# A change to a kernel

A Trainium2 kernel in Tile for eight cores. Each change is traced through the code before it is run; then its result is given, and at the end why.

## The inputs

From the reference program:

~~~python
D_MODEL = 1024
BATCH = 1
SEQ = 512
DEPTH = 1
D_MIX = D_MODEL
D_ATTN = D_MIX // 2
N_ATTN_HEADS = 8
HEAD_DIM = D_ATTN // N_ATTN_HEADS
D_CONV = D_MIX - D_ATTN
CONV_WIDTH = 31
Q_BLOCK = 128
D_IN_PROJ = 3 * D_ATTN + N_ATTN_HEADS + 2 * D_CONV
N_KEYS = 128
N_EXPERTS = N_KEYS * N_KEYS
PEER_HEADS = 8
PEER_QUERY_DIM = 256
PEER_HALF = PEER_QUERY_DIM // 2
PEER_TOPK = 16
PEER_CHUNK = 128
D_PLE = 256
EPS = 1e-6
LN_EPS = 1e-5
kernel_name = "hymba_fox_conformer_peer_layer"
_drawn_inputs = setup_float32
def setup_float32(seed: int = 0) -> dict:
    key = jax.random.key(0)
    ks = jax.random.split(key, 24)
    f32 = jnp.float32
    nrm = lambda k, shape, sc: jax.random.normal(k, shape, f32) * sc
    gain = lambda k, shape: 1.0 + 0.05 * jax.random.normal(k, shape, f32)
    L = DEPTH
    return {
        "x": nrm(ks[0], (BATCH, SEQ, D_MODEL), 1.0),
        "p": nrm(ks[1], (DEPTH, BATCH, SEQ, D_PLE), 1.0),
        "ln_mix": gain(ks[2], (L, D_MODEL)),
        "w_in": nrm(ks[3], (L, D_MODEL, D_IN_PROJ), D_MODEL ** -0.5),
        "b_fgate": 2.0 + 0.5 * jax.random.normal(ks[4], (L, N_ATTN_HEADS), f32),
        "q_norm": gain(ks[5], (L, HEAD_DIM)),
        "k_norm": gain(ks[6], (L, HEAD_DIM)),
        "conv_w": nrm(ks[7], (L, CONV_WIDTH, 1, D_CONV), CONV_WIDTH ** -0.5),
        "conv_b": nrm(ks[8], (L, D_CONV), 0.02),
        "conv_ln_g": gain(ks[9], (L, D_CONV)),
        "conv_ln_b": nrm(ks[10], (L, D_CONV), 0.02),
        "attn_out_norm": gain(ks[11], (L, D_ATTN)),
        "conv_out_norm": gain(ks[12], (L, D_CONV)),
        "w_out": nrm(ks[13], (L, D_MIX, D_MODEL), D_MIX ** -0.5),
        "ln_ffn": gain(ks[14], (L, D_MODEL)),
        "w_peer_q": nrm(ks[15], (L, D_MODEL, PEER_HEADS * PEER_QUERY_DIM), D_MODEL ** -0.5),
        "sub_keys1": nrm(ks[16], (L, N_KEYS, PEER_HALF), PEER_HALF ** -0.5),
        "sub_keys2": nrm(ks[17], (L, N_KEYS, PEER_HALF), PEER_HALF ** -0.5),
        "expert_u": nrm(ks[18], (L, N_EXPERTS, D_MODEL), D_MODEL ** -0.5),
        "expert_v": nrm(ks[19], (L, N_EXPERTS, D_MODEL), PEER_HEADS ** -0.5),
        "ln_pl": gain(ks[20], (L, D_MODEL)),
        "w_pl_gate": nrm(ks[21], (L, D_MODEL, D_MODEL), D_MODEL ** -0.5),
        "w_pl_proj": nrm(ks[22], (L, D_PLE, D_MODEL), D_PLE ** -0.5),
    }
def setup_float32(seed=0):
    import zlib
    import numpy as np
    out = dict(_drawn_inputs(seed))
    spreads = {}
    factors = {'conv_ln_b': 3.472, 'ln_pl': 8.0}
    for name, (base, spread) in spreads.items():
        noise = np.random.default_rng([zlib.crc32(name.encode()), seed]).standard_normal(out[name].shape)
        drawn = base * np.exp(spread * noise) if base else spread * noise
        out[name] = __import__('jax').numpy.asarray(drawn.astype(out[name].dtype))
    for name, factor in factors.items():
        out[name] = (out[name] * factor).astype(out[name].dtype)
    return out
def setup_inputs():
    return {k: jnp.asarray(v).astype(jnp.bfloat16) for k, v in setup_float32(0).items()}
~~~

## The kernel

This version passes the check below. Parts that the changes do not touch are left out, as marked.

~~~python
import numpy as np
import ml_dtypes
import concourse.bass as bass
import concourse.tile as tile
from concourse import mybir
F32 = mybir.dt.float32
BF = mybir.dt.bfloat16
I32 = mybir.dt.int32
AF = mybir.ActivationFunctionType
OP = mybir.AluOpType
AX = mybir.AxisListType
PSUM = bass.MemoryType.PSUM
GROUPS = [list(range(8))]
ALL = ("core_a", "core_b", "hbm")
def input_shard_spec():
    return {
        "b_fgate": (None, ALL),
        "conv_w": (None, None, None, ALL),
        "conv_b": (None, ALL),
        "expert_u": (None, ALL, None),
        "expert_v": (None, ALL, None),
    }
def bc(ap, axis, n):
    u = ap.unsqueeze(axis)
    shape = list(u.shape)
    shape[axis] = n
# ... lines 27 to 33 stand in the diff
    out = outs[0]
# ... lines 35 to 41 stand in the diff
                          mybir.DependencyInfo(mybir.DependencyClass.Sync, mybir.DependencyReason.DATA), reason="order")
        return inst
    def behind(inst, dep):
        tc.add_manual_dep(inst.ins, dep.ins.name,
                          mybir.DependencyInfo(mybir.DependencyClass.NoSync, mybir.DependencyReason.DATA), reason="order")
        return inst
    sb = tc.alloc_tile_pool(name="sb", bufs=1)
    wk = tc.alloc_tile_pool(name="wk", bufs=2)
    wk1 = tc.alloc_tile_pool(name="wk1", bufs=1)
    pa = tc.alloc_tile_pool(name="pa", bufs=4, space=PSUM)
    pb = tc.alloc_tile_pool(name="pb", bufs=4, space=PSUM)
    placed = []
    def t_(shape, dt, name, a=None, b=None):
        a, b = LIFE.get(name, (0, 5)) if a is None else (a, b)
        size = int(np.prod(shape[1:])) * (4 if dt in (F32, I32) else 2)
        size = -(-size // 64) * 64
        off = 0
        for lo, hi in sorted((lo, hi) for lo, hi, pa_, pb_ in placed if pa_ <= b and a <= pb_):
            if off + size <= lo:
                break
            off = max(off, hi)
        placed.append((off, off + size, a, b))
        return sb.tile(list(shape), dt, name=name, offset=off)
    def PA(shape=(128, 512), dt=F32):
        return pa.tile(list(shape), dt, name="pa_t", tag="pa")
# ... lines 67 to 74 stand in the diff
        for p in range(128):
# ... lines 76 to 83 stand in the diff
        np.ones((128, 128)),
        (p_[None, :] % 16 == p_[:, None] % 16) * 1.0,
    ], 1).astype(np.float32)
    code = np.zeros(NC_, np.int32)
    for a0, na, nb, off in SEGS:
        for a in range(na):
# ... lines 90 to 137 stand in the diff
    with nc.allow_non_contiguous_dma(reason="conv bias"):
        cbias_b = t_((64, 1), BF, "cbias_b")
        G.dma_start(cbias_b[:], ins["conv_b"].rearrange("a c -> c a"))
    xo = t_((64, 1024), BF, "xo")
    po = t_((64, 256), BF, "po")
    pin = ins["p"][0, 0]
    for i in range(4):
        G.dma_start(xo[i * 16:(i + 1) * 16, :], x[bass.ds(pid * 16 + i * 128, 16), :])
        G.dma_start(po[i * 16:(i + 1) * 16, :], pin[bass.ds(pid * 16 + i * 128, 16), :])
    UT = t_((128, 8, 2048), BF, "UT")
    eu = ins["expert_u"][0]
    k12T = t_((128, 2, 128), BF, "k12T")
    iota_i = t_((128, 4, 128), I32, "iota_i")
    G.iota(iota_i[:], [[0, 4], [1, 128]], base=0, channel_multiplier=0)
    iotam = t_((128, 128, 16), BF, "iotam")
    G.iota(iotam[:], [[1, 128], [0, 16]], base=0, channel_multiplier=0, allow_small_or_imprecise_dtypes=True)
    wq = t_((128, 8, 2048), BF, "wq")
    wq_d = ins["w_peer_q"][0].rearrange("(c p) n -> p c n", p=128)
    def warm(n):
        wps = PB((128, 512))
        for _ in range(n):
# ... lines 159 to 165 stand in the diff
    V.memset(mhalf[:], -0.5)
    one = t_((128, 1), F32, "one")
    V.memset(one[:], 1.0)
    uT = t_((128, 544), BF, "uT")
    V.memset(uT[:], 0.0)
    qkn = t_((128, 4, 2, 72), BF, "qkn")
# ... lines 172 to 313 stand in the diff
    pTs = [t_((128, 512), BF, "pT%d" % i) for i in range(4)]
# ... lines 315 to 325 stand in the diff
        T.matmul(sp[:, 0:W], qaT[:, i * 128:(i + 1) * 128], kaT[:, 0:W], start=True, stop=False)
        T.matmul(sp[:, W - 128:W], ident, neg, start=False, stop=True)
        V.tensor_reduce(nm[:, i:i + 1], sp[:, 0:W], AX.X, OP.max, negate=True)
        S.activation(pes[i][:, 0:W], sp[:, 0:W], AF.Exp, bias=nm[:, i:i + 1], accum_out=sm[:, i:i + 1])
    def a_t(i):
        tp = PB((128, 512), BF)
        for kb in range(i + 1):
            T.transpose(tp[:, kb * 128:(kb + 1) * 128], pes[i][:, kb * 128:(kb + 1) * 128], ident)
        V.tensor_copy(pTs[i][:, 0:(i + 1) * 128], tp[:, 0:(i + 1) * 128])
    def a_v(i):
        op = PB((128, 64))
        for kb in range(i + 1):
            T.matmul(op[:], pTs[i][:, kb * 128:(kb + 1) * 128], vn[:, kb, :], start=(kb == 0), stop=(kb == i))
        sps[i] = op
# ... lines 340 to 367 stand in the diff
            (recv,) = cc.sems
            inc = cc.remote_dma_broadcast_einops(dst, src, remote_sem=recv, **kw)
            cc.wait_inc(recv, inc, acquire=[dst])
    yrc = t_((128, 4, 64), BF, "yrc")
    exch(yrc[:].rearrange("p i c -> p (i c)"), ysc[:].rearrange("p i c -> p (i c)"), "e1c", rearrange="R (S j) c -> S (R j) c")
    a_v(2)
    a_o(2)
    a_t(3)
    a_v(3)
    a_o(3)
    yra = t_((128, 4, 64), BF, "yra")
    exch(yra[:].rearrange("p i c -> p (i c)"), ysa[:].rearrange("p i c -> p (i c)"), "e1a", rearrange="R (S j) c -> S (R j) c")
    hp = PA((128, 8, 64))
    for n in range(8):
        T.matmul(hp[:, n, :], xo[:, n * 128:(n + 1) * 128], ident[0:64, 0:64], start=(n == 0), stop=False)
    hn_ps = PA((128, 2, 256))
    for g in range(2):
        for q in range(4):
            T.matmul(hn_ps[32 * q:32 * q + 32, g, :], ident[0:64, 32 * g:32 * g + 32], xo[:, q * 256:(q + 1) * 256],
                     start=(g == 0), stop=False)
    sqc = t_((128, 4, 64), F32, "sqc")
# ... lines 389 to 395 stand in the diff
    stp = PB((128, 2, 4))
    T.matmul(stp[:].rearrange("p a i -> p (a i)"), selm, st[:].rearrange("p a i -> p (a i)"), start=True, stop=True)
    mo = t_((128, 2, 4), F32, "mo")
    V.tensor_scalar(mo[:], stp[:], 1.0 / 512, None, OP.mult)
    rv = t_((128, 4), F32, "rv")
    mu2 = t_((128, 4), F32, "mu2")
    V.tensor_tensor(mu2[:], mo[:, 1, :], mo[:, 1, :], OP.mult)
    V.tensor_tensor(mu2[:], mo[:, 0, :], mu2[:], OP.subtract)
    V.tensor_scalar(rv[:], mu2[:], 0.0, 1e-5, OP.max, OP.add)
    S.activation(rv[:], rv[:], AF.Ln)
    S.activation(rv[:], rv[:], AF.Exp, scale=-0.5)
    t0 = t_((128, 4, 64), F32, "t0")
    V.tensor_tensor(t0[:], yrc[:], bc(mo[:, 1, :], 2, 64), OP.subtract)
    S.activation(sqa[:], yra[:], AF.Square)
    V.tensor_tensor(t0[:], t0[:], bc(rv[:], 2, 64), OP.mult)
    V.tensor_tensor(t0[:], t0[:], bc(gains[:, 2, :], 1, 4), OP.mult)
    V.tensor_tensor(t0[:], t0[:], bc(gains[:, 3, :], 1, 4), OP.add)
    e0 = t_((128, 4, 64), F32, "e0")
    V.tensor_scalar(e0[:], t0[:], -1.0, 40.0, OP.mult, OP.min)
    S.activation(e0[:], e0[:], AF.Exp)
    S.activation(e0[:], e0[:], AF.Ln, bias=one[:])
    S.activation(e0[:], e0[:], AF.Exp, scale=-1.0)
    s1 = t_((128, 4), F32, "s1")
    V.tensor_reduce(s1[:], sqa[:], AX.X, OP.add)
    sp1 = PB((128, 4))
    T.matmul(sp1[:], selm, s1[:], start=True, stop=True)
    warm(4)
    ra = t_((128, 4), F32, "ra")
    S.activation(ra[:], sp1[:], AF.Ln, bias=eps6[:], scale=1.0 / 512)
    S.activation(ra[:], ra[:], AF.Exp, scale=-0.5)
    V.tensor_tensor(t0[:], t0[:], e0[:], OP.mult)
    S.activation(e0[:], t0[:], AF.Square)
    yn = t_((128, 4, 128), BF, "yn")
    ta = t_((128, 4, 64), F32, "ta")
    V.tensor_tensor(ta[:], yra[:], bc(ra[:], 2, 64), OP.mult)
    s2 = t_((128, 4), F32, "s2")
    V.tensor_reduce(s2[:], e0[:], AX.X, OP.add)
    sp2 = PB((128, 4))
    T.matmul(sp2[:], selm, s2[:], start=True, stop=True)
    warm(3)
    rcv = t_((128, 4), F32, "rcv")
    S.activation(rcv[:], sp2[:], AF.Ln, bias=eps6[:], scale=1.0 / 512)
    S.activation(rcv[:], rcv[:], AF.Exp, scale=-0.5)
    V.tensor_tensor(t0[:], t0[:], bc(gains[:, 1, :], 1, 4), OP.mult)
    V.tensor_tensor(yn[:, :, 0:64], ta[:], bc(gains[:, 0, :], 1, 4), OP.mult)
    V.tensor_tensor(yn[:, :, 64:128], t0[:], bc(rcv[:], 2, 64), OP.mult)
    yT = t_((128, 8, 4, 16), BF, "yT")
    tp = PB((128, 4, 128), BF)
    for i in range(4):
        T.transpose(tp[:, i, :], yn[:, i, :], ident)
    V.tensor_copy(yT[:].rearrange("p r i j -> p i r j"), tp[:].rearrange("p i (r j) -> p i r j", r=8))
    for n in range(8):
        for R in range(8):
            T.matmul(hp[:, n, :], wo[:, R, n * 128:(n + 1) * 128], yT[:, R, :, :].rearrange("p i j -> p (i j)"),
                     start=False, stop=(R == 7 and n == 7))
    def h_nat(r0, r1):
        for R in range(r0, r1):
            for g in range(2):
                for q in range(4):
                    T.matmul(hn_ps[32 * q:32 * q + 32, g, :], yT[:, R, 2 * g:2 * g + 2, :].rearrange("p i j -> p (i j)"),
                             wo[:, R, q * 256:(q + 1) * 256], start=False, stop=(R == 7 and g == 1))
# ... lines 457 to 464 stand in the diff
    ssp = PB((128, 64))
    for n in range(8):
        T.matmul(ssp[:], ones_b, hsq[:, n, :], start=(n == 0), stop=(n == 7))
    h_nat(3, 8)
    rb = t_((128, 64), F32, "rb")
    S.activation(rb[:], ssp[:], AF.Ln, bias=eps6[:], scale=1.0 / 1024)
    S.activation(rb[:], rb[:], AF.Exp, scale=-0.5)
    S.preload_act_table_set("gelu_apprx_tanh_and_others")
    xn = t_((128, 8, 64), BF, "xn")
    V.tensor_tensor(xn[:], hg[:], bc(rb[:], 1, 8), OP.mult)
    V.tensor_copy(hT[:], hp[:])
    xall = t_((128, 8, 8, 64), BF, "xall")
    exch(xall[:].rearrange("p r c t -> p r (c t)"), xn[:].rearrange("p c t -> p (c t)"), "e2",
         repeat="R p f -> S p R f")
    hnat = t_((128, 2, 256), F32, "hnat")
# ... lines 480 to 486 stand in the diff
        qp = PB((128, 8, 64))
        for m in range(8):
            col = (hh * 8 + m) * 128
            for c in range(8):
                T.matmul(qp[:, m, :], wq[:, c, col:col + 128], xn[:, c, :], start=(c == 0), stop=(c == 7))
        for f in range(2):
            dstv = qT[:, f, :, hh * 4:(hh + 1) * 4, :].rearrange("p a h t -> p h a t")
            srcv = qp[:].rearrange("p (h f) (a t) -> p f h a t", f=2, a=2)[:, f]
            if f == 0:
                S.activation(dstv, srcv, AF.Copy)
            else:
                V.tensor_copy(dstv, srcv)
    vv = t_((128, 16, 1024), BF, "vv")
    ev = ins["expert_v"][0].rearrange("(e p) n -> p e n", p=128)
    for i in range(4):
        D.dma_start(vv[:, i * 4:(i + 1) * 4, :], ev[:, i * 4:(i + 1) * 4, :])
    wp = t_((128, 2, 1024), BF, "wp")
    D.dma_start(wp[:], ins["w_pl_proj"][0].rearrange("(c p) n -> p c n", p=128))
    wg = t_((128, 8, 1024), BF, "wg")
    D.dma_start(wg[:], ins["w_pl_gate"][0].rearrange("(c p) n -> p c n", p=128))
    ha = t_((128, 16, 4, 8, 16), BF, "ha")
    def u_block(e):
        up = PA((128, 8, 64))
        for c in range(8):
            T.matmul(up[:], UT[:, c, e * 128:(e + 1) * 128], xall[:, :, c, :], start=(c == 0), stop=(c == 7))
        S.activation(ha[:, e, :, :, :], up[:].rearrange("p r (i j) -> p i r j", i=4), AF.Gelu_apprx_tanh)
    s_all = []
    for a in range(2):
        s_ps = PB((128, 2, 2, 128))
        for f in range(2):
            for rr in range(2):
                T.matmul(s_ps[:, f, rr, :], qT[:, f, a, 4 * rr:4 * rr + 4, :].rearrange("p h t -> p (h t)"),
                         k12T[:, f, :], start=True, stop=True)
        s_all.append(s_ps)
    def topk_a(a):
        spk = wk1.tile([128, 4, 128], I32, name="spk")
        V.scalar_tensor_tensor(spk[:].rearrange("p f k -> p (f k)"),
                               s_all[a][:].bitcast(I32).rearrange("p f r k -> p (f r k)"), ~127,
                               iota_i[:].rearrange("p r k -> p (r k)"), OP.bitwise_and, OP.bitwise_or)
        spf = spk[:].bitcast(F32)
        v12 = wk.tile([128, 4, 16], F32, name="v12")
        sr = wk1.tile([128, 4, 128], F32, name="sr")
        for b in range(4):
            V.max(v12[:, b, 0:8], spf[:, b, :])
# ... lines 531 to 534 left out
        ii = wk.tile([128, 4, 16], I32, name="ii")
        ib = wk.tile([128, 4, 16], BF, name="ib")
        cand = wk.tile([128, 2, NC_], F32, name="cand")
        for n, (a0, na, nb, off) in enumerate(SEGS):
            V.tensor_tensor(cand[:, :, off:off + na * nb].rearrange("p r (a b) -> p r a b", a=na),
                            bc(v12[:, 0:2, a0:a0 + na], 3, nb), bc(v12[:, 2:4, 0:nb], 2, na), OP.add)
            if n == 0:
                V.tensor_scalar(ii[:], v12[:].bitcast(I32), 127, None, OP.bitwise_and)
        V.tensor_copy(ib[:], ii[:])
        candp = wk.tile([128, 2, NC_], I32, name="candp")
        V.scalar_tensor_tensor(candp[:].rearrange("p r k -> p (r k)"),
                               cand[:].bitcast(I32).rearrange("p r k -> p (r k)"), ~255,
                               cit[:], OP.bitwise_and, OP.bitwise_or)
        cpf = candp[:].bitcast(F32)
        kk = wk.tile([128, 2, 16], F32, name="kk")
        cr = wk.tile([128, 2, NC_], F32, name="cr")
# ... lines 551 to 557 left out
        abi = wk.tile([128, 2, 32], I32, name="abi")
        kki = kk[:].bitcast(I32).rearrange("p r k -> p (r k)")
        V.tensor_scalar(abi[:, 0, :], kki, 4, 15, OP.logical_shift_right, OP.bitwise_and)
        V.tensor_scalar(abi[:, 1, :], kki, 15, None, OP.bitwise_and)
        V.tensor_tensor(eg2[:], kk[:], bc(kk[:, :, 0], 2, 16), OP.subtract)
# ... lines 563 to 565 left out
    def topk_b(ib, abb, eg2):
        S.activation(eg2[:], eg2[:], AF.Tanh, scale=0.5)
        val = wk.tile([128, 3, 32], BF, name="val")
        oh = wk1.tile([128, 4, 16, 16], BF, name="oh")
        V.tensor_tensor(oh[:], bc(abb[:], 2, 16), bc(iota16, 1, 4), OP.is_equal)
        den = wk.tile([128, 2, 16], F32, name="den")
        V.tensor_scalar(den[:], eg2[:], -1.0, 1.0, OP.mult, OP.add)
        oh2 = wk1.tile([128, 4, 16, 16], BF, name="oh2")
        V.tensor_tensor(oh2[:], oh[:], bc(ib[:], 3, 16), OP.mult)
        V.reciprocal(den[:], den[:])
        with nc.allow_low_precision("exact small integers"):
            V.tensor_reduce(val[:, 0:2, :].rearrange("p f (r k) -> p (f r) k", r=2), oh2[:].rearrange("p b j k -> p b k j"), AX.X, OP.add)
        V.scalar_tensor_tensor(eg2[:], eg2[:], 1.0, den[:], OP.add, OP.mult)
        zs = wk.tile([128, 2], F32, name="zs")
        V.tensor_reduce(zs[:], eg2[:], AX.X, OP.add)
        V.reciprocal(zs[:], zs[:])
        V.tensor_tensor(val[:, 2, :].rearrange("p (r k) -> p r k", r=2), eg2[:], bc(zs[:], 2, 16), OP.mult)
# ... lines 583 to 586 left out
    def g_chunk(a, vT, ch, gsend):
        ts = slice(ch * 16, ch * 16 + 16)
        p1 = wk.tile([128, 128, 16], BF, name="p1")
        p2 = wk.tile([128, 128, 16], BF, name="p2")
        V.tensor_tensor(p2[:], iotam[:], bc(vT[:, 1, ts], 1, 128), OP.is_equal)
        V.tensor_tensor(p1[:], iotam[:], bc(vT[:, 0, ts], 1, 128), OP.is_equal)
        V.tensor_tensor(p1[:], p1[:], bc(vT[:, 2, ts], 1, 128), OP.mult)
        for q4 in range(4):
            gp = PB((128, 4, 128))
            for tt in range(4):
                k = q4 * 4 + tt
                T.matmul(gp[:, tt, :], p2[:, :, k], p1[:, :, k], start=True, stop=True)
            t0_ = ch * 16 + q4 * 4
            S.activation(gsend[:, :, :, t0_:t0_ + 4].rearrange("p c i t -> p t (c i)"), gp[:], AF.Copy)
    def g_send(a, gsend):
        gall = t_((128, 8, 16, 32), BF, "gall%d" % a)
        exch(gall[:].rearrange("p r i t -> p r (i t)"), gsend[:].rearrange("p s i t -> p s (i t)"), "e3%d" % a,
             rearrange="R p S f -> S p R f")
        galls.append(gall)
    def mul_tile(j):
        g = galls[j // 2][:].rearrange("p r e (i j) -> p i e r j", i=2)[:, j % 2]
        for e0_ in (0, 8):
            V.tensor_tensor(ha[:, e0_:e0_ + 8, j, :, :], ha[:, e0_:e0_ + 8, j, :, :], g[:, e0_:e0_ + 8], OP.mult)
    precv = t_((128, 4, 1024), BF, "precv")
    def v_half(j, half):
        c = half * 512
        psend = t_((128, 512), BF, "psendh%d" % half, 4.5, 5)
        ps = PA((128, 512))
        for e in range(16):
            T.matmul(ps[:], ha[:, e, j, :, :].rearrange("p r j -> p (r j)"), vv[:, e, c:c + 512],
                     start=(e == 0), stop=(e == 15))
        S.activation(psend[:, 0:256], ps[:, 0:256], AF.Copy)
        V.tensor_copy(psend[:, 256:512], ps[:, 256:512])
        exch(precv[:, j, c:c + 512], psend[:], "r%d%d" % (j, half), rearrange="R (S j) f -> S (R j) f")
    def v_tile(j):
        psend = wk.tile([128, 1024], BF, name="psend")
        ps0, ps1 = PA((128, 512)), PA((128, 512))
        for e in range(16):
            lw = ha[:, e, j, :, :].rearrange("p r j -> p (r j)")
            T.matmul(ps0[:], lw, vv[:, e, 0:512], start=(e == 0), stop=(e == 15))
            T.matmul(ps1[:], lw, vv[:, e, 512:1024], start=(e == 0), stop=(e == 15))
        S.activation(psend[:, 0:512], ps0[:], AF.Copy)
        V.tensor_copy(psend[:, 512:1024], ps1[:])
        exch(precv[:, j, :], psend[:], "r%d" % j, rearrange="R (S j) f -> S (R j) f")
    gsends = [t_((128, 8, 16, 32), BF, "gsend0")] * 2
# ... lines 632 to 657 left out
    ppT = t_((128, 2, 64), BF, "ppT")
    tp = PB((128, 2, 64), BF)
    for c in range(2):
        T.transpose(tp[:, c, :], po[:, c * 128:(c + 1) * 128], ident[0:64, 0:64])
    V.tensor_copy(ppT[:], tp[:])
# ... lines 663 to 665 left out
    pph = t_((128, 2, 256), F32, "pph")
    ppp = PB((128, 2, 256))
    for c in range(2):
        for g in range(2):
            for q in range(4):
                T.matmul(ppp[32 * q:32 * q + 32, g, :], ppT[:, c, 32 * g:32 * g + 32], wp[:, c, q * 256:(q + 1) * 256],
# ... lines 672 to 675 left out
    def tail_a(g):
# ... lines 677 to 689 left out
        h2T = t_((128, 8, 32), F32, "h2T%d" % g, 4.5, 5)
        h2g = t_((128, 8, 32), BF, "h2g%d" % g, 4.5, 5)
        h2s = t_((128, 8, 32), BF, "h2s%d" % g, 4.5, 5)
# ... lines 693 to 695 left out
        h2p = t_((128, 256), F32, "h2p%d" % g, 4.5, 5)
        V.tensor_tensor(h2p[:], hnat[:, g, :], pnat[:], OP.add)
        return h2g, h2s, h2p
    def tail_b(g, h2g, h2s, h2p, engs):
# ... lines 700 to 711 left out
        r2 = wk.tile([128, 1], F32, name="r2")
        V.tensor_scalar(r2[:], ss2[:], 4.0 / 1024, 4e-6, OP.mult, OP.add)
        G.tensor_tensor(r2[:], r2[:], mhalf[:], OP.pow)
        th = t_((128, 256), F32, "th%d" % g, 4.5, 5)
        S.activation(th[:], gps[:], AF.Tanh, scale=r2[:])
        V.tensor_tensor(th[:], th[:], pph[:, g, :], OP.mult)
        osend = t_((128, 256), BF, "osend%d" % g, 4.5, 5)
        V.tensor_tensor(osend[:], th[:], h2p[:], OP.add)
        oall = t_((128, 8, 256), BF, "oall%d" % g)
# ... lines 721 to 737 left out
~~~

## The check

Each version is built for the chip and then run in the instruction-level simulator with its race detector on. The run must end, and the outputs must be finite and agree with the reference within bounds. A version can fail by a data race, a semaphore race, a deadlock, NaN or inf, wrong values, a read of memory that it has not written, or a refusal by the build. The simulator fills memory that was never written with NaN and refuses most reads of bytes that still belong to an earlier tile. Tile gives a tile its slot at its first write; tiles of one tag take their slots in the order in which the code first writes them, while other ready work may be reordered; a deadlock over slots is found when the kernel is built.

## Change 1, to the kernel above

~~~diff
--- before.py
+++ after.py
@@ -27,7 +27,7 @@
     return u.to_broadcast(shape)
 SEGS = [(0, 1, 16, 0), (1, 1, 8, 16), (2, 2, 5, 24), (4, 4, 3, 34), (8, 8, 1, 46)]
 NC_ = 54
-LIFE = {'gmix_b': (0, 0), 'gmix': (0, 0), 'qkg': (0, 0), 'bfg': (0, 0), 'cwb': (0, 0), 'cbias_b': (0, 0), 'cbias': (0, 0), 'xT': (0, 0), 'win': (0, 0), 'xsq': (0, 0), 'zf': (0, 0), 'ms': (0, 0), 'r': (0, 0), 'sqk': (0, 0), 'ssk': (0, 0), 'epq': (0, 0), 'qkn': (0, 0), 'qt0': (0, 0), 'qkgain': (0, 0), 'vn': (0, 0), 'fl': (0, 0), 'bff': (0, 0), 'fa': (0, 0), 'lf': (0, 0), 'Fn': (0, 0), 'ag': (0, 0), 'eg': (0, 0), 'ud': (0, 0), 'qaT': (0, 0), 'kaT': (0, 0), 'uT': (0, 0), 'cwf': (0, 0), 'dw': (0, 0), 'cvT': (0, 0), 'ysend': (0, 1), 'gains': (0, 1), 'yrecv': (1, 1), 'sq': (1, 1), 'st': (1, 1), 'mo': (1, 1), 'ra': (1, 1), 'mu2': (1, 1), 'yn': (1, 1), 't0': (1, 1), 'e0': (1, 1), 'ta': (1, 1), 's2': (1, 1), 'rcv': (1, 1), 'hsq': (1, 1), 'rb': (1, 1), 'hg': (1, 1), 'wo': (0, 1), 'xo': (0, 1), 'po': (0, 4), 'wp': (2, 4), 'yT': (1, 1), 'pT2': (0, 0), 'xn': (1, 1.5), 'wq': (0, 1.5), 'UT': (0, 3), 'xall': (1, 3), 'k12T': (0, 5), 'qT': (1.5, 5), 'iotam': (0, 5), 'iota_i': (0, 5), 'cit': (0, 5), 'ha': (2, 5), 'vv': (2, 5), 'wg': (2, 5), 'precv': (3.5, 5), 'oall': (5, 5), 'h2p': (3.5, 5), 'h2T': (3.5, 5), 'h2g': (3.5, 5), 'h2s': (3.5, 5), 'r2': (3.5, 5), 'th': (3.5, 5), 'osend': (3.5, 5), 'hT': (1, 5), 'hnat': (1, 5), 'pph': (1, 5), 'xg': (0, 0), 'gsend0': (2, 4), 'gsend1': (2, 4), 'gall0': (2, 4), 'gall1': (2, 5), 'pe0': (0, 0), 'pe1': (0, 0), 'pe2': (0, 0), 'pe3': (0, 0), 'pT0': (0, 0), 'pT1': (0, 0), 'pT2_': (0, 0), 'pT3': (0, 0), 'nm': (0, 0), 'sm': (0, 0), 'rc': (0, 0), 'sqc': (1, 1), 'sqa': (1, 1), 'rv': (1, 1), 's1': (1, 1), 'ysa': (0, 1), 'ysc': (0, 1), 'yrc': (1, 1), 'yra': (1, 1), 'arrived': (1, 5), 'ppT': (4, 4), 'oall0': (4.5, 5), 'oall1': (4.5, 5)}
+LIFE = {'xT0': (0, 0), 'xT1': (0, 0), 'cwr': (0, 0), 'cst': (0, 1), 'g24': (0, 0), 'gcol': (0, 5), 'nr': (0, 0), 'sq64': (0, 0), 'gmix_b': (0, 0), 'gmix': (0, 0), 'qkg': (0, 0), 'bfg': (0, 0), 'cwb': (0, 0), 'cbias_b': (0, 0), 'cbias': (0, 0), 'xT': (0, 0), 'win': (0, 0), 'xsq': (0, 0), 'zf': (0, 0), 'ms': (0, 0), 'r': (0, 0), 'sqk': (0, 0), 'ssk': (0, 0), 'epq': (0, 0), 'qkn': (0, 0), 'qt0': (0, 0), 'qkgain': (0, 0), 'vn': (0, 0), 'fl': (0, 0), 'bff': (0, 0), 'fa': (0, 0), 'lf': (0, 0), 'Fn': (0, 0), 'ag': (0, 0), 'eg': (0, 0), 'ud': (0, 0), 'qaT': (0, 0), 'kaT': (0, 0), 'uT': (0, 0), 'cwf': (0, 0), 'dw': (0, 0), 'cvT': (0, 0), 'ysend': (0, 1), 'gains': (0, 1), 'yrecv': (1, 1), 'sq': (1, 1), 'st': (1, 1), 'mo': (1, 1), 'ra': (1, 1), 'mu2': (1, 1), 'yn': (1, 1), 't0': (1, 1), 'e0': (1, 1), 'ta': (1, 1), 's2': (1, 1), 'rcv': (1, 1), 'hsq': (1, 1), 'rb': (1, 1), 'hg': (1, 1), 'wo': (0, 1), 'xo': (0, 1), 'po': (0, 4), 'wp': (2, 4), 'yT': (1, 1), 'pT2': (0, 0), 'xn': (1, 1.5), 'wq': (0, 1.5), 'UT': (0, 3), 'xall': (1, 3), 'k12T': (0, 5), 'qT': (1.5, 5), 'iotam': (0, 5), 'iota_i': (0, 5), 'cit': (0, 5), 'ha': (2, 5), 'vv': (2, 5), 'wg': (2, 5), 'precv': (3.5, 5), 'oall': (5, 5), 'h2p': (3.5, 5), 'h2T': (3.5, 5), 'h2g': (3.5, 5), 'h2s': (3.5, 5), 'r2': (3.5, 5), 'th': (3.5, 5), 'osend': (3.5, 5), 'hT': (1, 5), 'hnat': (1, 5), 'pph': (1, 5), 'xg': (0, 0), 'gsend0': (2, 4), 'gsend1': (2, 4), 'gall0': (2, 4), 'gall1': (2, 5), 'pe0': (0, 0), 'pe1': (0, 0), 'pe2': (0, 0), 'pe3': (0, 0), 'pT0': (0, 0), 'pT1': (0, 0), 'pT2_': (0, 0), 'pT3': (0, 0), 'nm': (0, 0), 'sm': (0, 0), 'rc': (0, 0), 'sqc': (1, 1), 'sqa': (1, 1), 'rv': (1, 1), 's1': (1, 1), 'ysa': (0, 1), 'ysc': (0, 1), 'yrc': (1, 1), 'yra': (1, 1), 'arrived': (1, 5), 'ppT': (4, 4), 'oall0': (4.5, 5), 'oall1': (4.5, 5)}
 def kernel(tc: tile.TileContext, ins: dict, outs: list) -> None:
     nc = tc.nc
     V, S, G, T, D = nc.vector, nc.scalar, nc.gpsimd, nc.tensor, nc.sync
@@ -35,7 +35,6 @@
     ET = mybir.EngineType
     order = tc.manual_schedule(engines={ET.PE, ET.DVE, ET.Activation, ET.SP})
     order.__enter__()
-    S.preload_act_table_set("natural_log_exp_and_others")
     pid = G.partition_id()
     def after(inst, dep):
         tc.add_manual_dep(inst.ins, dep.ins.name,
@@ -67,8 +66,8 @@
     def PB(shape=(128, 512), dt=F32):
         return pb.tile(list(shape), dt, name="pb_t", tag="pb")
     p_ = np.arange(128)
+    csa = np.concatenate([np.eye(128), np.concatenate([np.eye(64), np.eye(64)], 0)], 1).astype(ml_dtypes.bfloat16)
     cols = []
-    cols.append(np.eye(128))
     cols.append(np.where(p_[None, :] > p_[:, None], -1e30, 0.0))
     selj = np.zeros((128, 4, 64))
     for j in range(4):
@@ -76,8 +75,6 @@
             selj[p, j, j * 16 + p % 16] = 1
     cols.append(selj.reshape(128, 256))
     cols.append(np.broadcast_to(np.repeat(np.arange(16), 16)[None, :], (128, 256)))
-    cols.append(np.ones((128, 128)))
-    cols.append(np.concatenate([np.eye(64), np.eye(64)], 0))
     cbf = np.concatenate(cols, 1).astype(ml_dtypes.bfloat16)
     cf = np.concatenate([
         (p_[None, :] >= p_[:, None]) * 1.0,
@@ -90,48 +87,45 @@
             for b in range(nb):
                 code[off + a * nb + b] = (a0 + a) * 16 + b
     ci = np.broadcast_to(np.tile(code, 2)[None], (128, 2 * NC_)).astype(np.int32)
+    ca_d = nc.inline_tensor(csa, name="cst_a")
     cb_d = nc.inline_tensor(cbf, name="cst_bf")
     cf_d = nc.inline_tensor(cf, name="cst_f")
     ci_d = nc.inline_tensor(np.ascontiguousarray(ci), name="cst_i")
     x = ins["x"][0]
-    xT = t_((128, 8, 512), BF, "xT")
-    def colraw(name, src, n, eng):
-        tb = t_((128, n), BF, name + "_b")
-        with nc.allow_non_contiguous_dma(reason="gain column"):
-            eng.dma_start(tb[:], src.rearrange("(c p) -> p c", p=128))
-        return tb
-    def colf(name, tb, n):
-        tf = t_((128, n), F32, name)
-        V.tensor_copy(tf[:], tb[:])
-        return tf
-    gmix_b = colraw("gmix", ins["ln_mix"][0], 8, D)
-    D.dma_start_transpose(xT[:, :, 0:256], x[0:256, :])
-    S.dma_start_transpose(xT[:, :, 256:512], x[256:512, :])
-    win = t_((128, 8, 324), BF, "win")
+    xTs = [t_((128, 8, 256), BF, "xT%d" % h) for h in range(2)]
+    D.dma_start_transpose(xTs[0][:], x[0:256, :])
+    cst = t_((128, 192), BF, "cst")
+    g24 = t_((24, 128), BF, "g24")
+    cwr = t_((16, 128), BF, "cwr")
+    V.memset(cwr[:], 0.0)
+    S.dma_start(g24[0:8, :], ins["ln_mix"][0].rearrange("(c p) -> c p", p=128))
+    S.dma_start(cst[:], ca_d[:, :])
+    S.dma_start(g24[8:16, :], ins["ln_ffn"][0].rearrange("(c p) -> c p", p=128))
+    S.dma_start(g24[16:24, :], ins["ln_pl"][0].rearrange("(c p) -> c p", p=128))
+    cw_d = ins["conv_w"][0, :, 0, :]
+    S.dma_start(cwr[0:15, :], cw_d[0:30, :].rearrange("(m a) c -> m (a c)", a=2))
+    S.dma_start(cwr[15:16, 0:64], cw_d[30:31, :])
+    S.preload_act_table_set("natural_log_exp_and_others")
+    ident = cst[:, 0:128]
+    i2s = cst[:, 128:192]
+    win = t_((128, 8, 321), BF, "win")
     w_in = ins["w_in"][0].rearrange("(c p) n -> p c n", p=128)
+    wl = []
+    for n, base in enumerate([0, 512, 1024, 1544, 2056]):
+        wl.append(G.dma_start(win[:, :, n * 64:(n + 1) * 64], w_in[:, :, bass.ds(pid * 64 + base, 64)]))
     with nc.allow_non_contiguous_dma(reason="one gate column"):
-        G.dma_start(win[:, :, 320:321], w_in[:, :, bass.ds(pid + 1536, 1)])
-    for n, base in enumerate([0, 512, 1024, 1544, 2056]):
-        G.dma_start(win[:, :, n * 64:(n + 1) * 64], w_in[:, :, bass.ds(pid * 64 + base, 64)])
+        wl.append(G.dma_start(win[:, :, 320:321], w_in[:, :, bass.ds(pid + 1536, 1)]))
+    after(D.dma_start_transpose(xTs[1][:], x[256:512, :]), wl[1])
     cb = t_(cbf.shape, BF, "cb")
     D.dma_start(cb[:], cb_d[:, :])
-    ident = cb[:, 0:128]
-    neg = cb[:, 128:256]
-    selj_t = cb[:, 256:512].rearrange("p (j m) -> p j m", j=4)
-    iota16 = cb[:, 512:768].rearrange("p (j k) -> p j k", j=16)
-    ones_b = cb[:, 768:896]
-    i2s = cb[:, 896:960]
+    neg = cb[:, 0:128]
+    selj_t = cb[:, 128:384].rearrange("p (j m) -> p j m", j=4)
+    iota16 = cb[:, 384:640].rearrange("p (j k) -> p j k", j=16)
     bfg = t_((128, 1), BF, "bfg")
     G.dma_start(bfg[:], ins["b_fgate"][0].partition_broadcast(128))
     qkg = t_((128, 2, 64), BF, "qkg")
     G.dma_start(qkg[:, 0, :], ins["q_norm"][0].partition_broadcast(128))
     G.dma_start(qkg[:, 1, :], ins["k_norm"][0].partition_broadcast(128))
-    cwb = t_((128, 16), BF, "cwb")
-    G.memset(cwb[:], 0.0)
-    cw_d = ins["conv_w"][0, :, 0, :]
-    with nc.allow_non_contiguous_dma(reason="conv taps"):
-        G.dma_start(cwb[0:64, :], cw_d[0:31:2, :].rearrange("w c -> c w"))
-        G.dma_start(cwb[64:128, 0:15], cw_d[1:31:2, :].rearrange("w c -> c w"))
     cft = t_(cf.shape, F32, "cft")
     G.dma_start(cft[:], cf_d[:, :])
     tri, ones_f, selm = cft[:, 0:128], cft[:, 128:256], cft[:, 256:384]
@@ -159,7 +153,9 @@
             T.matmul(wps[:], wsc[:, 0:128], wsc[:], start=True, stop=True)
     wsc = t_((128, 512), BF, "wsc")
     V.memset(wsc[:], 0.0)
-    warm(20)
+    ones_b = t_((128, 128), BF, "ones_b")
+    V.memset(ones_b[:], 1.0)
+    warm(5)
     eps6 = t_((128, 1), F32, "eps6")
     V.memset(eps6[:], 1e-6)
     mhalf = t_((128, 1), F32, "mhalf")
@@ -172,142 +168,114 @@
     V.memset(qkn[:, :, 0, 64:67], 1.0)
     lf = t_((128, 2, 4), F32, "lf")
     V.memset(lf[:, 1, :], 0.0)
-    gmix = colf("gmix", gmix_b, 8)
+    gps0 = PB((128, 24), BF)
+    T.transpose(gps0[:], g24[:], ident[0:24, 0:24])
+    gcol = t_((128, 24), F32, "gcol")
+    V.tensor_copy(gcol[:], gps0[:])
+    gmix, gffn, gpl = gcol[:, 0:8], gcol[:, 8:16], gcol[:, 16:24]
+    warm(11)
     xg = t_((128, 8, 512), BF, "xg")
     xsq = t_((128, 8, 512), BF, "xsq")
-    zf = t_((128, 4, 320), F32, "zf")
-    sqk = t_((128, 4, 128), F32, "sqk")
     ssk = t_((128, 4, 2), F32, "ssk")
-    rs_ps = PB((128, 2, 4))
+    sq64 = t_((128, 64), F32, "sq64")
+    rs_ps = PB((128, 4))
     def x_half(hf):
         hs = slice(hf * 256, hf * 256 + 256)
         for c in range(8):
-            V.tensor_scalar(xg[:, c, hs], xT[:, c, hs], gmix[:, c:c + 1], None, OP.mult)
-        S.activation(xsq[:, 0:5, hs], xT[:, 0:5, hs], AF.Square)
-        return V.tensor_tensor(xsq[:, 5:8, hs], xT[:, 5:8, hs], xT[:, 5:8, hs], OP.mult)
+            V.tensor_scalar(xg[:, c, hs], xTs[hf][:, c, :], gmix[:, c:c + 1], None, OP.mult)
+        S.activation(xsq[:, 0:5, hs], xTs[hf][:, 0:5, :], AF.Square)
+        return V.tensor_tensor(xsq[:, 5:8, hs], xTs[hf][:, 5:8, :], xTs[hf][:, 5:8, :], OP.mult)
     def sums(i):
         for c in range(8):
-            T.matmul(rs_ps[:, 1, i:i + 1], xg[:, c, i * 128:(i + 1) * 128], win[:, c, 320:321], start=(c == 0), stop=(c == 7))
+            T.matmul(rs_ps[:, i:i + 1], xsq[:, c, i * 128:(i + 1) * 128], ones_b[:, 0:1], start=(c == 0), stop=(c == 7))
+    def z_mm(i):
+        zp = PA((128, 321))
         for c in range(8):
-            T.matmul(rs_ps[:, 0, i:i + 1], xsq[:, c, i * 128:(i + 1) * 128], ones_b[:, 0:1], start=(c == 0), stop=(c == 7))
-    def z_mm(i):
-        zp = PA((128, 320))
-        for c in range(8):
-            T.matmul(zp[:], xg[:, c, i * 128:(i + 1) * 128], win[:, c, 0:320], start=(c == 0), stop=(c == 7))
+            T.matmul(zp[:], xg[:, c, i * 128:(i + 1) * 128], win[:, c, :], start=(c == 0), stop=(c == 7))
         return zp
-    def z_out(i, zp):
-        S.activation(sqk[:, i, :], zp[:, 0:128], AF.Square)
-        S.activation(zf[:, i, :], zp[:], AF.Copy)
-    def z_red(i):
-        V.tensor_reduce(ssk[:, i, :], sqk[:, i, :].rearrange("p (a d) -> p a d", a=2), AX.X, OP.add)
-    x_half(0)
-    sums(0)
-    sums(1)
-    warm(8)
-    x_done = x_half(1)
-    for i in range(2):
-        d = D.dma_start_transpose(UT[:, :, i * 512:(i + 1) * 512], eu[i * 512:(i + 1) * 512, :])
-        if i == 0:
-            after(d, x_done)
-    D.dma_start_transpose(k12T[:, 0:1, :], ins["sub_keys1"][0])
-    D.dma_start_transpose(k12T[:, 1:2, :], ins["sub_keys2"][0])
-    gains = t_((128, 4, 64), BF, "gains")
-    for n, nm in enumerate(["attn_out_norm", "conv_out_norm", "conv_ln_g", "conv_ln_b"]):
-        D.dma_start(gains[:, n, :], bc(ins[nm][0].rearrange("(r c) -> r c", r=8), 1, 16))
-    wo = t_((128, 8, 1024), BF, "wo")
-    w_out = ins["w_out"][0]
-    D.dma_start(wo[0:64, :, :], w_out[0:512, :].rearrange("(r p) n -> p r n", p=64))
-    D.dma_start(wo[64:128, :, :], w_out[512:1024, :].rearrange("(r p) n -> p r n", p=64))
-    gffn_b = colraw("gffn", ins["ln_ffn"][0], 8, D)
-    gpl_b = colraw("gpl", ins["ln_pl"][0], 8, D)
-    cit = t_((128, 2 * NC_), I32, "cit")
-    D.dma_start(cit[:], ci_d[:, :])
-    bff = t_((128, 1), F32, "bff")
-    V.tensor_copy(bff[:], bfg[:])
-    cbias = t_((64, 1), F32, "cbias")
-    z0 = z_mm(0)
-    z1 = z_mm(1)
-    sums(2)
-    sums(3)
-    z2 = z_mm(2)
-    z3 = z_mm(3)
-    warm(4)
-    z_out(0, z0)
-    z_out(1, z1)
-    z_red(0)
-    qkgain = t_((128, 64), F32, "qkgain")
-    V.tensor_tensor(qkgain[:], qkg[:, 0, :], qkg[:, 1, :], OP.mult)
-    V.tensor_scalar(qkgain[:], qkgain[:], 0.125, None, OP.mult)
-    z_red(1)
     ms = t_((128, 4), F32, "ms")
-    V.tensor_scalar(ms[:], rs_ps[:, 0, :], 1.0 / 1024, 1e-6, OP.mult, OP.add)
     r = t_((128, 4), F32, "r")
-    S.activation(r[:], ms[:], AF.Ln)
-    S.activation(r[:], r[:], AF.Exp, scale=-0.5)
+    nr = t_((128, 4), F32, "nr")
     epq = t_((128, 4), F32, "epq")
-    V.tensor_scalar(epq[:], ms[:], 64e-6, None, OP.mult)
     fl = t_((128, 4), F32, "fl")
-    V.tensor_tensor(fl[:], rs_ps[:, 1, :], r[:], OP.mult)
-    V.tensor_scalar(fl[:], fl[:], bff[:, 0:1], None, OP.add)
     fa = t_((128, 4), F32, "fa")
-    V.scalar_tensor_tensor(fa[:], fl[:], -1.0, fl[:], OP.mult, OP.min)
-    S.activation(fa[:], fa[:], AF.Exp)
-    S.activation(fa[:], fa[:], AF.Ln, bias=one[:])
-    z_out(2, z2)
-    z_out(3, z3)
-    ag = t_((128, 4, 128), F32, "ag")
-    V.tensor_scalar(fl[:], fl[:], 0.0, None, OP.min)
-    dw = t_((128, 16, 64), BF, "dw")
-    V.tensor_tensor(dw[:], bc(i2s, 1, 16), bc(cwb[:], 2, 64), OP.mult)
-    V.tensor_tensor(ag[:, 0:2, :], zf[:, 0:2, 192:320], bc(r[:, 0:2], 2, 128), OP.mult)
-    V.tensor_tensor(lf[:, 0, :], fl[:], fa[:], OP.subtract)
-    for i in range(1, 4):
-        V.tensor_tensor(lf[:, 1, i:i + 1], lf[:, 1, i - 1:i], lf[:, 0, i - 1:i], OP.add)
-    F_ps = PB((128, 4))
-    T.matmul(F_ps[:], tri, lf[:, 0, :], start=True, stop=False)
-    T.matmul(F_ps[:], ones_f, lf[:, 1, :], start=False, stop=True)
-    warm(4)
-    z_red(2)
-    z_red(3)
-    V.tensor_tensor(ssk[:], ssk[:], bc(epq[:], 2, 2), OP.add)
-    S.activation(ssk[:], ssk[:], AF.Ln, scale=1.0 / 64)
-    S.activation(ssk[:], ssk[:], AF.Exp, scale=-0.5)
-    V.tensor_tensor(ag[:, 2:4, :], zf[:, 2:4, 192:320], bc(r[:, 2:4], 2, 128), OP.mult)
     eg = t_((128, 4, 64), F32, "eg")
-    V.tensor_scalar(eg[:], ag[:, :, 64:128], -1.0, 40.0, OP.mult, OP.min)
-    S.activation(eg[:], eg[:], AF.Exp)
-    S.activation(eg[:], eg[:], AF.Ln, bias=one[:])
-    S.activation(eg[:], eg[:], AF.Exp, scale=-1.0)
+    ud = t_((128, 4, 64), BF, "ud")
+    vn = t_((128, 4, 64), BF, "vn")
     Fn = t_((128, 4), F32, "Fn")
-    qt0 = t_((128, 4, 64), F32, "qt0")
-    zqk = zf[:, :, 0:128].rearrange("p i (a d) -> p i a d", a=2)
-    V.tensor_scalar(Fn[:], F_ps[:], -1.0, None, OP.mult)
-    V.tensor_tensor(qt0[:], zqk[:, :, 0, :], bc(ssk[:, :, 0], 2, 64), OP.mult)
-    V.tensor_copy(qkn[:, :, 1, 64], Fn[:])
-    V.tensor_tensor(qkn[:, :, 0, 0:64], qt0[:], bc(qkgain[:], 1, 4), OP.mult)
-    V.tensor_tensor(Fn[:], Fn[:], qkn[:, :, 1, 64], OP.subtract)
-    V.tensor_tensor(qkn[:, :, 1, 0:64], zqk[:, :, 1, :], bc(ssk[:, :, 1], 2, 64), OP.mult)
-    V.tensor_copy(qkn[:, :, 1, 65], Fn[:])
-    ud = t_((128, 4, 2, 64), BF, "ud")
-    V.tensor_tensor(ud[:, :, 0, :], ag[:, :, 0:64], eg[:], OP.mult)
-    V.tensor_tensor(Fn[:], Fn[:], qkn[:, :, 1, 65], OP.subtract)
-    V.tensor_copy(ud[:, :, 1, :], ud[:, :, 0, :])
-    V.tensor_copy(qkn[:, :, 1, 66], Fn[:])
+    zps = {}
+    def p_rms(h):
+        hc = slice(2 * h, 2 * h + 2)
+        V.tensor_scalar(ms[:, hc], rs_ps[:, hc], 1.0 / 1024, 1e-6, OP.mult, OP.add)
+        V.tensor_scalar(epq[:, hc], ms[:, hc], 64e-6, None, OP.mult)
+        S.activation(r[:, hc], ms[:, hc], AF.Ln)
+        S.activation(r[:, hc], r[:, hc], AF.Exp, scale=-0.5)
+        V.tensor_scalar(nr[:, hc], r[:, hc], -1.0, None, OP.mult)
+    def p_sq(i):
+        S.activation(sq64[:], zps[i][:, 0:64], AF.Square, accum_out=ssk[:, i, 0:1])
+        S.activation(sq64[:], zps[i][:, 64:128], AF.Square, accum_out=ssk[:, i, 1:2])
+    def p_eg(i):
+        V.tensor_scalar(eg[:, i, :], zps[i][:, 256:320], nr[:, i:i + 1], 40.0, OP.mult, OP.min)
+    def p_f(i):
+        V.tensor_scalar(fl[:, i:i + 1], zps[i][:, 320:321], r[:, i:i + 1], bff[:, 0:1], OP.mult, OP.add)
+    def p_sig(h):
+        e = eg[:, 2 * h:2 * h + 2, :]
+        S.activation(e, e, AF.Exp)
+        S.activation(e, e, AF.Ln, bias=one[:])
+        S.activation(e, e, AF.Exp, scale=-1.0)
+    def p_fa(h):
+        hc = slice(2 * h, 2 * h + 2)
+        V.scalar_tensor_tensor(fa[:, hc], fl[:, hc], -1.0, fl[:, hc], OP.mult, OP.min)
+        S.activation(fa[:, hc], fa[:, hc], AF.Exp)
+        S.activation(fa[:, hc], fa[:, hc], AF.Ln, bias=one[:])
+        V.tensor_scalar(fl[:, hc], fl[:, hc], 0.0, None, OP.min)
+    def p_ssk(h):
+        hc = slice(2 * h, 2 * h + 2)
+        V.tensor_tensor(ssk[:, hc, :], ssk[:, hc, :], bc(epq[:, hc], 2, 2), OP.add)
+        S.activation(ssk[:, hc, :], ssk[:, hc, :], AF.Ln, scale=1.0 / 64)
+        S.activation(ssk[:, hc, :], ssk[:, hc, :], AF.Exp, scale=-0.5)
+    def p_lf(h):
+        hc = slice(2 * h, 2 * h + 2)
+        V.tensor_tensor(lf[:, 0, hc], fl[:, hc], fa[:, hc], OP.subtract)
+        for i in range(max(1, 2 * h), 2 * h + 2):
+            V.tensor_tensor(lf[:, 1, i:i + 1], lf[:, 1, i - 1:i], lf[:, 0, i - 1:i], OP.add)
+        F_ps = PB((128, 2))
+        T.matmul(F_ps[:], tri, lf[:, 0, hc], start=True, stop=False)
+        T.matmul(F_ps[:], ones_f, lf[:, 1, hc], start=False, stop=True)
+        return F_ps
+    def p_u(i):
+        V.scalar_tensor_tensor(ud[:, i, :], zps[i][:, 192:256], r[:, i:i + 1], eg[:, i, :], OP.mult, OP.mult)
+    def p_qk(i):
+        V.scalar_tensor_tensor(qkn[:, i, 0, 0:64], zps[i][:, 0:64], ssk[:, i, 0:1], qkgain[:], OP.mult, OP.mult)
+        V.tensor_scalar(qkn[:, i, 1, 0:64], zps[i][:, 64:128], ssk[:, i, 1:2], None, OP.mult)
+    def p_v(i):
+        S.activation(vn[:, i, :], zps[i][:, 128:192], AF.Copy, scale=r[:, i:i + 1])
+    def p_F(h, F_ps):
+        hc = slice(2 * h, 2 * h + 2)
+        V.tensor_scalar(Fn[:, hc], F_ps[:], -1.0, None, OP.mult)
+        V.tensor_copy(qkn[:, hc, 1, 64], Fn[:, hc])
+        V.tensor_tensor(Fn[:, hc], Fn[:, hc], qkn[:, hc, 1, 64], OP.subtract)
+        V.tensor_copy(qkn[:, hc, 1, 65], Fn[:, hc])
+        V.tensor_tensor(Fn[:, hc], Fn[:, hc], qkn[:, hc, 1, 65], OP.subtract)
+        V.tensor_copy(qkn[:, hc, 1, 66], Fn[:, hc])
     qaT = t_((67, 512), BF, "qaT")
     kaT = t_((67, 512), BF, "kaT")
-    def tr4(n, src):
-        tp = PB((128, 512), BF)
-        for i in range(4):
-            T.transpose(tp[0:n, i * 128:(i + 1) * 128], src(i), ident)
-        return tp
-    tq = tr4(67, lambda i: qkn[:, i, 0, 0:67])
-    S.activation(qaT[:], tq[0:67, :], AF.Copy)
-    tu = tr4(128, lambda i: ud[:, i, :, :].rearrange("p a c -> p (a c)"))
-    V.tensor_copy(uT[0:64, 30:542], tu[0:64, :])
-    S.activation(uT[64:128, 29:541], tu[64:128, :], AF.Copy)
-    tk = tr4(67, lambda i: qkn[:, i, 1, 0:67])
-    V.tensor_copy(kaT[:], tk[0:67, :])
-    vn = t_((128, 4, 64), BF, "vn")
+    def tr_qk(h, which, dst, eng):
+        tp = PB((128, 256), BF)
+        for i in range(2):
+            T.transpose(tp[0:67, i * 128:(i + 1) * 128], qkn[:, 2 * h + i, which, 0:67], ident)
+        if eng is S:
+            S.activation(dst[:, h * 256:(h + 1) * 256], tp[0:67, :], AF.Copy)
+        else:
+            V.tensor_copy(dst[:, h * 256:(h + 1) * 256], tp[0:67, :])
+    def tr_u(h):
+        tp = PB((128, 256))
+        for i in range(2):
+            for a in range(2):
+                T.matmul(tp[64 * a:64 * a + 64, i * 128:(i + 1) * 128], ud[:, 2 * h + i, :], ident,
+                         start=(i == 0), stop=(i == 1))
+        V.tensor_copy(uT[0:64, 30 + 256 * h:286 + 256 * h], tp[0:64, :])
+        S.activation(uT[64:128, 29 + 256 * h:285 + 256 * h], tp[64:128, :], AF.Copy)
     ysa = t_((128, 4, 64), BF, "ysa")
     ysc = t_((128, 4, 64), BF, "ysc")
     pes = [t_((128, 512), BF, "pe%d" % i) for i in range(4)]
@@ -315,11 +283,21 @@
     nm = t_((128, 4), F32, "nm")
     sm = t_((128, 4), F32, "sm")
     rc = t_((128, 4), F32, "rc")
-    cps = PA((64, 512))
-    def conv(m0, m1):
+    cvT = t_((64, 512), BF, "cvT")
+    dw = t_((128, 16, 64), BF, "dw")
+    sps = {}
+    def conv(h, m0, m1):
+        if m0 == 0:
+            sps["c", h] = PA((64, 256))
         for m in range(m0, m1):
-            T.matmul(cps[:], dw[:, m, :], uT[:, 2 * m:2 * m + 512], start=(m == 0), stop=(m == 15))
-    sps = {}
+            T.matmul(sps["c", h][:], dw[:, m, :], uT[:, 2 * m + 256 * h:2 * m + 256 * h + 256], start=(m == 0), stop=(m == 15))
+    def conv_out(h):
+        S.activation(cvT[:, 256 * h:256 * h + 256], sps["c", h][:], AF.Identity, bias=cbias[:])
+    def conv_tr(h):
+        tc_ = PB((128, 2, 64), BF)
+        for i in range(2):
+            T.transpose(tc_[:, i, :], cvT[:, (2 * h + i) * 128:(2 * h + i + 1) * 128], ident[0:64, 0:64])
+        V.tensor_copy(ysc[:, 2 * h:2 * h + 2, :], tc_[:])
     def a_s(i):
         W = (i + 1) * 128
         sp = PA((128, 512))
@@ -340,28 +318,100 @@
     def a_o(i):
         V.reciprocal(rc[:, i:i + 1], sm[:, i:i + 1])
         V.tensor_scalar(ysa[:, i, :], sps[i][:], rc[:, i:i + 1], None, OP.mult)
-    conv(0, 4)
+    x_half(0)
+    bff = t_((128, 1), F32, "bff")
+    qkgain = t_((128, 64), F32, "qkgain")
+    cbias = t_((64, 1), F32, "cbias")
+    sums(0)
+    sums(1)
+    cwp = PB((128, 16), BF)
+    T.transpose(cwp[:], cwr[:], ident[0:16, 0:16])
+    V.tensor_tensor(dw[:], bc(i2s, 1, 16), bc(cwp[:], 2, 64), OP.mult)
+    V.tensor_copy(bff[:], bfg[:])
+    V.tensor_tensor(qkgain[:], qkg[:, 0, :], qkg[:, 1, :], OP.mult)
+    V.tensor_scalar(qkgain[:], qkgain[:], 0.125, None, OP.mult)
+    V.tensor_copy(cbias[:], cbias_b[:])
+    p_rms(0)
+    zps[0] = z_mm(0)
+    zps[1] = z_mm(1)
+    warm(2)
+    for i in range(2):
+        p_sq(i)
+    x_done = x_half(1)
+    after(D.dma_start_transpose(UT[:, :, 0:512], eu[0:512, :]), x_done)
+    D.dma_start_transpose(k12T[:, 0:1, :], ins["sub_keys1"][0])
+    D.dma_start_transpose(k12T[:, 1:2, :], ins["sub_keys2"][0])
+    gains = t_((128, 4, 64), BF, "gains")
+    for n, nm_ in enumerate(["attn_out_norm", "conv_out_norm", "conv_ln_g", "conv_ln_b"]):
+        D.dma_start(gains[:, n, :], bc(ins[nm_][0].rearrange("(r c) -> r c", r=8), 1, 16))
+    wo = t_((128, 8, 1024), BF, "wo")
+    w_out = ins["w_out"][0]
+    for R in range(0, 8, 2):
+        D.dma_start(wo[0:64, R:R + 2, :], w_out[R * 64:R * 64 + 128, :].rearrange("(r p) n -> p r n", p=64))
+        D.dma_start(wo[64:128, R:R + 2, :], w_out[512 + R * 64:512 + R * 64 + 128, :].rearrange("(r p) n -> p r n", p=64))
+    cit = t_((128, 2 * NC_), I32, "cit")
+    D.dma_start(cit[:], ci_d[:, :])
+    p_eg(0)
+    p_eg(1)
+    p_f(0)
+    p_f(1)
+    p_sig(0)
+    p_fa(0)
+    p_ssk(0)
+    p_v(0)
+    p_v(1)
+    zps[2] = z_mm(2)
+    sums(2)
+    sums(3)
+    zps[3] = z_mm(3)
+    p_u(0)
+    p_u(1)
+    F0 = p_lf(0)
+    p_qk(0)
+    p_qk(1)
+    p_rms(1)
+    tr_u(0)
+    p_F(0, F0)
+    p_eg(2)
+    p_f(2)
+    p_eg(3)
+    p_f(3)
+    p_sig(1)
+    tr_qk(0, 0, qaT, V)
+    p_fa(1)
+    tr_qk(0, 1, kaT, V)
+    p_sq(2)
+    p_sq(3)
+    conv(0, 0, 8)
+    p_u(2)
+    p_u(3)
+    p_ssk(1)
+    tr_u(1)
+    conv(0, 8, 16)
+    F1 = p_lf(1)
+    p_v(2)
+    p_v(3)
+    p_qk(2)
+    p_qk(3)
+    p_F(1, F1)
+    conv(1, 0, 8)
+    conv_out(0)
+    tr_qk(1, 0, qaT, V)
+    conv(1, 8, 16)
+    tr_qk(1, 1, kaT, V)
+    conv_tr(0)
+    conv_out(1)
     a_s(0)
-    conv(4, 8)
     a_s(1)
-    conv(8, 12)
-    V.tensor_copy(cbias[:], cbias_b[:])
-    V.tensor_tensor(vn[:], zf[:, :, 128:192], bc(r[:], 2, 64), OP.mult)
+    conv_tr(1)
+    a_s(2)
     a_t(0)
-    conv(12, 16)
-    a_s(2)
-    cvT = t_((64, 512), BF, "cvT")
-    S.activation(cvT[:], cps[:], AF.Identity, bias=cbias[:])
+    a_s(3)
     a_t(1)
     a_v(0)
-    tc_ = PB((128, 4, 64), BF)
-    for i in range(4):
-        T.transpose(tc_[:, i, :], cvT[:, i * 128:(i + 1) * 128], ident[0:64, 0:64])
-    V.tensor_copy(ysc[:], tc_[:])
-    a_s(3)
     a_o(0)
+    a_t(2)
     a_v(1)
-    a_t(2)
     a_o(1)
     def exch(dst, src, stream, **kw):
         with tc.collective(replica_groups=GROUPS, shared_outs=[dst], sems=1, stream=stream) as cc:
@@ -389,7 +439,7 @@
     sqa = t_((128, 4, 64), F32, "sqa")
     first = S.activation(sqc[:], yrc[:], AF.Square)
     wq_loads = [D.dma_start(wq[:, i:i + 1, :], wq_d[:, i:i + 1, :]) for i in range(8)]
-    after(wq_loads[1], first)
+    after(wq_loads[0], first)
     st = t_((128, 2, 4), F32, "st")
     V.tensor_reduce(st[:, 1, :], yrc[:], AX.X, OP.add)
     V.tensor_reduce(st[:, 0, :], sqc[:], AX.X, OP.add)
@@ -457,8 +507,6 @@
     hT = t_((128, 8, 64), F32, "hT")
     hsq = t_((128, 8, 64), BF, "hsq")
     S.activation(hsq[:], hp[:], AF.Square)
-    gffn = colf("gffn", gffn_b, 8)
-    gpl = colf("gpl", gpl_b, 8)
     hg = t_((128, 8, 64), F32, "hg")
     V.tensor_tensor(hg[:], hp[:], bc(gffn[:], 2, 64), OP.mult)
     h_nat(0, 3)
@@ -480,7 +528,7 @@
     V.tensor_copy(hnat[:], hn_ps[:])
     arrived = t_((1, 256), BF, "arrived")
     D.dma_start(arrived[:], xall[0:1, 0, 0:4, :])
-    for i in range(2, 4):
+    for i in range(1, 4):
         D.dma_start_transpose(UT[:, :, i * 512:(i + 1) * 512], eu[i * 512:(i + 1) * 512, :])
     qT = t_((128, 2, 2, 8, 32), BF, "qT")
     for hh in range(2):
~~~

### Trace

1. The hunks in order.
- LIFE gains xT0, xT1, cst (0,1), g24, gcol (0,5), cwr, nr, sq64.
- The table preload moves below the first ACT DMAs.
- The identity and `i2s` move from `cb` to `cst`. `cb` shrinks to 640 columns.
- xT splits into two tiles. Gain columns come from `g24` by a PE transpose, and conv taps from `cwr`.
- `win` becomes 321 wide, and the second x transpose waits on `wl[1]`.
- `ones_b` becomes a tile. The warm counts change.
- The projection is rewritten per half, read straight from the four PA banks; `zf` goes.
- `ud` becomes single, conv runs in halves, and attention is reordered.
- `after(wq_loads[0], first)`; `gffn` and `gpl` become slices; three UT transposes instead of two follow `arrived`.

2. Tap layout. Row m of `cwr` holds tap 2m in columns 0:64 and tap 2m+1 in 64:128, for m=0..14. `S.dma_start(cwr[15:16, 0:64], cw_d[30:31, :])` gives row 15, and its other half stays zero from `V.memset(cwr[:], 0.0)`. Transposed, partition a*64+c, column m holds tap 2m+a, as in the old `cwb`. `dw` takes one PSUM input (`cwp`) and one SBUF input (`i2s`), which VectorE permits.

3. Gains. `g24` is fully written by three 8-row DMAs. Its transpose is [128,24], copied to `gcol`. Slices 0:8, 8:16 and 16:24 are ln_mix, ln_ffn and ln_pl, in the order of use, and `gcol` lives to phase 5.

4. `rs_ps` now has four columns. Does `start` for column 1 destroy column 0? The Trainium skill's PSUM page says `first_mm` clears bits, not data, and column 0 is already complete. `sums(2)` follows `p_rms(0)`, which reads the same tile; Tile orders that pair.

5. `tr_u`: four matmuls write partitions 64a.. and columns 128i... For i=0, a=0 starts quadrants 0–1 and a=1 starts quadrants 2–3. At i=1 there is no start, the bits on columns 128:256 are clear, so the data overwrites. Both copies of `ud.T` come out right, in fp32, 1024 bytes.

6. Conv window. For h=0, m=15, uT columns 30:286 are read. Rows 64:128 have only 29:285 from `tr_u(0)`; column 285 comes from `tr_u(1)`, which stands before `conv(0, 8, 16)`. Its weight is zero anyway, and `uT` was memset. `conv(0, 0, 8)` reaches column 269. For h=1, m=15 the end is 542, inside 544.

7. Projection arithmetic.
- `eg` is min(-r·z, 40), then Exp, Ln(1+.), Exp(-.), so a sigmoid.
- `p_u` gives z·r·sigmoid, with columns 192:256 and 256:320 matching bases 1544 and 2056.
- `p_f` uses column 320, where the gate weight lands.
- `ssk` gets both sums by `accum_out`, plus 64e-6·ms, as before.
- `p_lf(1)` continues from `lf[:, 1, 1]` and `lf[:, 0, 1]`, both written by `p_lf(0)`.
- `qkn` columns 64:67 of q are set by the earlier memset, and columns 64:67 of k by `p_F`.

8. PA slots, four. z0..z3 fill them. conv h=0 needs z0: its last readers, `p_qk(0)` and `p_u(0)`, stand before. conv h=1 needs z1, freed by `p_qk(1)`. `a_s(0)` and `a_s(1)` need z2 and z3: `p_qk(2)` and `p_qk(3)` are earlier. `a_s(2)` and `a_s(3)` need the conv banks: `conv_out(0)` and `conv_out(1)` are earlier. One z tile is 1284 bytes, one bank.

9. PB slots, four. warm, gps0, warm, rs_ps, cwp, warm, F0, then `tr_u(0)` wants a free slot. `p_rms(1)`, the last reader of rs_ps, is just before. `tr_u(1)` wants a slot too; F0 is read by `p_F(0, F0)` earlier. F1 wants one next, and `tr_u(0)` is already copied out. Later tiles find a free slot too, with no wait on a later instruction.

10. `cst` lives (0,1), yet `ident` is used in the ppT transposes, `ident[0:64, 0:64]`, after phase 2. Is something placed over it before that? Placement: xT0 0, xT1 4096, cst 8192:8576, g24, cwr, win 9088:14272, cb 14272. Phase-1 tiles overlap life 1 and so avoid it: the run from yrc to rcv ends at 7680, yT goes to 8576, hT (1,5) to 9600:11648. From 1.5 on: qT 0:2048 and wp 2048:6144. The gap 6144:9600 is 3456 bytes.

11. The big tiles, vv (32768, exactly the old wq range 59456:92224), wg, ha, gsend0, gall and precv, all need at least 8192 and do not fit that gap. ppT (256) goes at 6144. pph is (1,5) and avoids cst. So no printed tile covers 8192:8576 before the ppT transposes.

12. At 4.5 the small tail tiles (psendh, h2T, h2g, h2s, h2p, th, osend) fill upward from 2048 and can reach 8192. That would fail only if `ident` were read there or later; the printed tail lines show no such read, and the rest is left out. The short life of `cst` is thus wrong in form, but is covered by no printed tile in time.

13. Operands. `S.activation(vn..., AF.Copy, scale=r[:, i:i + 1])` uses a pointer scale, which the ScalarE page allows in general. `T.matmul(ssp[:], ones_b, ...)` now hands over a tile without `[:]`; the Trainium skill does not say whether that is taken, so a residual build risk stays.

14. DMA. `after(..., wl[1])` depends on a gpsimd load needing only `pid`; no cycle. All crossbar transposes now issue from SP, one stream instead of two. UT block 1 moves after `arrived`, which reads `xall`, and the u blocks read all of `UT` through tracked writes.

15. Weighing. The riskiest access is the late read of `ident` in `cst`. The line that closes it is the first-fit test `if off + size <= lo`, under which the large phase-2 tiles cannot enter the gap. Values, slots and PSUM groups hold. A pass is forecast, with leftover risk in hidden late uses of `ident` and the bare `ones_b`.

Verdict before the run: it passes the check (chance of passing: 70 in 100).

### Result

The version passed the check.

## Why change 1 passed

A near version deadlocked:

~~~text
concourse.bass_interp.DeadlockException: Deadlock detected!
Tile pa_t_428 (needed by I-429, InstMatmult from kernel.py::293) is waiting for a slot of tag 'pa' of pool 'pa' (bufs=4); all of that tag's slots are held by pa_t_274, pa_t_283, pa_t_342, pa_t_367.
If the tiles on a line above must be live at the same time, raise bufs= for their tag or give some of them another tag.
Core 0, ins I-430, InstMatmult from kernel.py::293 deadlocked waiting for instruction I-429, InstMatmult from kernel.py::293 to start in instruction I-430
Core 0, ins I-431, InstMatmult from kernel.py::293 deadlocked waiting for instruction I-430, InstMatmult from kernel.py::293 to start in instruction I-431
[cut]
~~~

From that version to this one:

~~~diff
--- before.py
+++ after.py
@@ -359,4 +359,6 @@
     p_fa(0)
     p_ssk(0)
+    p_v(0)
+    p_v(1)
     zps[2] = z_mm(2)
     sums(2)
@@ -388,6 +390,6 @@
     conv(0, 8, 16)
     F1 = p_lf(1)
-    p_v(0)
-    p_v(1)
+    p_v(2)
+    p_v(3)
     p_qk(2)
     p_qk(3)
@@ -400,6 +402,4 @@
     conv_tr(0)
     conv_out(1)
-    p_v(2)
-    p_v(3)
     a_s(0)
     a_s(1)
~~~

The tightest place is the `pa` tag: `bufs=4`, and `zps[0]` to `zps[3]` occupy all four slots when `conv(0, 0, 8)` first writes its `PA((64, 256))` tile. That write needs every reader of `zps[0]` ahead of it: `p_sq(0)`, `p_eg(0)`, `p_f(0)`, `p_v(0)`, `p_u(0)` and `p_qk(0)`. The line that keeps this right is `p_v(0)` placed after `p_ssk(0)`, before `zps[2] = z_mm(2)`.

In the near version `p_v(0)` stood after `F1 = p_lf(1)`. `manual_schedule` lists PE and Activation, so their code order is taken as kept. On ScalarE `p_v(0)` then followed the `uT[64:128, ...]` copy of `tr_u(1)`. That copy needs the matmuls of `tr_u(1)`, which on PE follow `conv(0, 0, 8)`. The convolution waited for the slot of `zps[0]`, and its release waited behind the convolution.

The message fits: I-429, a matmul, waits for a slot of tag `pa`, all four held; I-430 and I-431 queue behind it. Counting from the hunk header, its source line is the matmul in `conv`. The ids show that the four holders are `zps[0]` to `zps[3]`: 274 and 283 lie 9 apart, one tile and the eight matmuls of `z_mm(0)`, and 342 and 367 lie 25 apart, one tile, the eight matmuls of `z_mm(2)` and the sixteen of `sums(2)` and `sums(3)`. The rule comes from the message and the code: a tile of a full tag waits for a slot's release.

On a chip. No chip run of this version is shown, and a pass in the simulator leaves that open.

The trace in hindsight. Step 8 decided it: four slots, and readers of each old tile placed ahead of the new one. It listed only "`p_qk(0)` and `p_u(0)`" for `zps[0]`, omitting `p_v(0)`, a ScalarE reader and the one that deadlocked the near version. It compared code positions without following the ScalarE queue through `tr_u(1)`, so the real risk was closed only in part.

Recounts agree: 1284 bytes for a z tile, `win` at 9088:14272, `wq` at 59456:92224, the gap of 3456 bytes.

The pass settles the doubt over bare `ones_b` in step 13, and shows no failure from a late use of `ident`, which step 12 left resting on omitted lines.

To carry over. When matmul results stay in PSUM for several engines to read, list every reader of the tile whose slot comes next, and follow each reader's own queue back to check that nothing ahead of it depends on the matmul waiting for that slot.
